# Rework of the first sequence's Fourier output stage: residual add by accumulating DMA, and reordered loads, folds and clears around it

A Trainium2 kernel in Tile, reviewed for correctness before it was run.

## The reference

~~~python
import jax, jax.numpy as jnp
from jax import lax
import numpy as np
D_MODEL = 1024
BATCH = 1
SEQ = 512
DEPTH = 2
DEC_BATCH = 1
DEC_SEQ = 512
PAST_LEN = 128
N_MIXERS = 2
N_FGROUPS = 8
F_GROUP = D_MODEL // N_FGROUPS
HEAD_DIM = 128
N_HEADS = D_MODEL // HEAD_DIM
N_KV_HEADS = 2
KV_GROUP = N_HEADS // N_KV_HEADS
QKV_DIM = (N_HEADS + 2 * N_KV_HEADS) * HEAD_DIM
AXIS_DIM = HEAD_DIM // 2
ROPE_THETA = 10000.0
GRID_W = 64
Q_BLOCK = 128
D_FF = 4 * D_MODEL
EPS = 1e-6
kernel_name = "fourier_gqa_axial_hybrid_encoder"
def rms_norm(x, g):
    x32 = x.astype(jnp.float32)
    y = x32 * lax.rsqrt(jnp.mean(x32 * x32, axis=-1, keepdims=True) + EPS)
    return (y * g.astype(jnp.float32)).astype(x.dtype)
def fourier_mix(h, w_out):
    B, S, _ = h.shape
    hg = h.astype(jnp.float32).reshape(B, S, N_FGROUPS, F_GROUP)
    f = jnp.fft.fft2(hg, axes=(1, 3), norm="ortho").real
    f = f.reshape(B, S, D_MODEL).astype(h.dtype)
    return f @ w_out
def axial_angles(S):
    rows = S // GRID_W
    row = jnp.repeat(jnp.arange(rows, dtype=jnp.float32), GRID_W)
    col = jnp.tile(jnp.arange(GRID_W, dtype=jnp.float32), rows)
    inv = ROPE_THETA ** (-jnp.arange(0, AXIS_DIM, 2, dtype=jnp.float32) / AXIS_DIM)
    return row[:, None] * inv[None, :], col[:, None] * inv[None, :]
def rope_1d(x, ang):
    c = jnp.cos(ang)[:, None, :]
    s = jnp.sin(ang)[:, None, :]
    x1, x2 = jnp.split(x, 2, axis=-1)
    return jnp.concatenate([x1 * c - x2 * s, x2 * c + x1 * s], axis=-1)
def axial_rope(x, ang_row, ang_col):
    x32 = x.astype(jnp.float32)
    xr, xc = jnp.split(x32, 2, axis=-1)
    return jnp.concatenate([rope_1d(xr, ang_row), rope_1d(xc, ang_col)], axis=-1)
def gqa_attention(h, w_qkv, q_gain, k_gain, w_o):
    B, S, _ = h.shape
    qkv = h @ w_qkv
    q = qkv[..., : N_HEADS * HEAD_DIM].reshape(B, S, N_HEADS, HEAD_DIM)
    k = qkv[..., N_HEADS * HEAD_DIM:(N_HEADS + N_KV_HEADS) * HEAD_DIM].reshape(B, S, N_KV_HEADS, HEAD_DIM)
    v = qkv[..., (N_HEADS + N_KV_HEADS) * HEAD_DIM:].reshape(B, S, N_KV_HEADS, HEAD_DIM)
    q = rms_norm(q, q_gain)
    k = rms_norm(k, k_gain)
    ang_row, ang_col = axial_angles(S)
    q = axial_rope(q, ang_row, ang_col) * (HEAD_DIM ** -0.5)
    k = axial_rope(k, ang_row, ang_col)
    n_blk = S // Q_BLOCK
    qb = q.reshape(B, n_blk, Q_BLOCK, N_KV_HEADS, KV_GROUP, HEAD_DIM).transpose(1, 0, 2, 3, 4, 5)
    def one_block(q_blk):
        s = jnp.einsum("bqkgd,bskd->bkgqs", q_blk, k)
        p = jax.nn.softmax(s, axis=-1)
        return jnp.einsum("bkgqs,bskd->bqkgd", p.astype(v.dtype), v)
    o = lax.map(one_block, qb)
    o = o.transpose(1, 0, 2, 3, 4, 5).reshape(B, S, N_HEADS * HEAD_DIM).astype(h.dtype)
    return o @ w_o
def sq_relu_mlp(h, w_up, w_down):
    a = jnp.maximum(h @ w_up, 0)
    return (a * a) @ w_down
def trunk(x, fourier_norm, fourier_w_out, attn_norm, attn_w_qkv, attn_q_norm, attn_k_norm,
          attn_w_o, mlp_norm, mlp_w_up, mlp_w_down, final_norm):
    for i in range(DEPTH):
        j = i // N_MIXERS
        if i % N_MIXERS == 0:
            x = x + fourier_mix(rms_norm(x, fourier_norm[j]), fourier_w_out[j])
        else:
            x = x + gqa_attention(rms_norm(x, attn_norm[j]), attn_w_qkv[j], attn_q_norm[j],
                                  attn_k_norm[j], attn_w_o[j])
        x = x + sq_relu_mlp(rms_norm(x, mlp_norm[i]), mlp_w_up[i], mlp_w_down[i])
    return rms_norm(x, final_norm)
def setup_inputs(seed: int = 0) -> dict:
    key = jax.random.key(seed)
    ks = jax.random.split(key, 16)
    n_a = (DEPTH + N_MIXERS - 1) // N_MIXERS
    n_b = DEPTH // N_MIXERS
    f32 = jnp.float32
    def w(k, shape, fan_in):
        return jax.random.normal(k, shape, f32) * (fan_in ** -0.5)
    def gain(k, shape):
        return 1.0 + 0.02 * jax.random.normal(k, shape, f32)
    return {
        "x_prompt": jax.random.normal(ks[0], (BATCH, SEQ, D_MODEL), f32),
        "x_sample": jax.random.normal(ks[1], (DEC_BATCH, DEC_SEQ, D_MODEL), f32),
        "fourier_norm": gain(ks[2], (n_a, D_MODEL)),
        "fourier_w_out": w(ks[3], (n_a, D_MODEL, D_MODEL), D_MODEL),
        "attn_norm": gain(ks[4], (n_b, D_MODEL)),
        "attn_w_qkv": w(ks[5], (n_b, D_MODEL, QKV_DIM), D_MODEL),
        "attn_q_norm": gain(ks[6], (n_b, HEAD_DIM)),
        "attn_k_norm": gain(ks[7], (n_b, HEAD_DIM)),
        "attn_w_o": w(ks[8], (n_b, N_HEADS * HEAD_DIM, D_MODEL), N_HEADS * HEAD_DIM),
        "mlp_norm": gain(ks[9], (DEPTH, D_MODEL)),
        "mlp_w_up": w(ks[10], (DEPTH, D_MODEL, D_FF), D_MODEL),
        "mlp_w_down": w(ks[11], (DEPTH, D_FF, D_MODEL), D_FF),
        "final_norm": gain(ks[12], (D_MODEL,)),
    }
def reference(x_prompt, x_sample, fourier_norm, fourier_w_out, attn_norm, attn_w_qkv, attn_q_norm,
              attn_k_norm, attn_w_o, mlp_norm, mlp_w_up, mlp_w_down, final_norm):
    y_prompt = trunk(x_prompt, fourier_norm, fourier_w_out, attn_norm, attn_w_qkv, attn_q_norm,
                     attn_k_norm, attn_w_o, mlp_norm, mlp_w_up, mlp_w_down, final_norm)
    y_sample = trunk(x_sample, fourier_norm, fourier_w_out, attn_norm, attn_w_qkv, attn_q_norm,
                     attn_k_norm, attn_w_o, mlp_norm, mlp_w_up, mlp_w_down, final_norm)
    return (y_prompt, y_sample)
_drawn_inputs = setup_inputs
def setup_inputs(seed=0):
    import zlib
    import numpy as np
    out = dict(_drawn_inputs(seed))
    spreads = {}
    factors = {'fourier_norm': 4.252,
     'attn_norm': 8.0,
     'attn_q_norm': 8.0,
     'attn_k_norm': 8.0,
     'final_norm': 2.895}
    for name, (base, spread) in spreads.items():
        noise = np.random.default_rng([zlib.crc32(name.encode()), seed]).standard_normal(out[name].shape)
        drawn = base * np.exp(spread * noise) if base else spread * noise
        out[name] = __import__('jax').numpy.asarray(drawn.astype(out[name].dtype))
    for name, factor in factors.items():
        out[name] = (out[name] * factor).astype(out[name].dtype)
    return out
~~~

## The kernel before

This version passed the check below.

Parts that the change does not touch are left out, as marked.

~~~python
import math
from itertools import chain
from contextlib import nullcontext
import numpy as np
import concourse.bass as bass
import concourse.tile as tile
from concourse import mybir
from concourse._compat import with_exitstack
from concourse.masks import make_identity
F32 = mybir.dt.float32
F32R = mybir.dt.float32r
BF16 = mybir.dt.bfloat16
AF = mybir.ActivationFunctionType
ALU = mybir.AluOpType
AX = mybir.AxisListType
P = 128
D = 1024
S = 512
NSEQ = 2
NT = S // P
KC = D // P
DFF = 4096
NF = DFF // P
NH = 8
NKV = 2
HD = 128
EPS = 1e-6
GRID_W = 64
ROPE_THETA = 10000.0
NP = NF // 2
AHEAD = 8
PLAIN = 2
ROW, SUM = ("b11", "b21"), ("b22", "t1", "t2", "t3", "t4")
GROUPS = ((0, 4), (4, 4), (8, 4), (12, 4)), ((2, 4), (6, 4), (10, 2), (12, 4))
# ... lines 35 to 37 left out
def trunk_kernel(ctx, tc, x_in, xt_in, y_out, tables, rope, gfour, gcol, grow, gfin,
# ... lines 39 to 41 left out
    cons = ctx.enter_context(tc.tile_pool(name="cons", bufs=1))
    rawp = ctx.enter_context(tc.tile_pool(name="rawp", bufs=5))
    wp = ctx.enter_context(tc.tile_pool(name="wp", bufs=4))
    act = ctx.enter_context(tc.tile_pool(name="act", bufs=38))
    tmp = ctx.enter_context(tc.tile_pool(name="tmp", bufs=8))
    sm = ctx.enter_context(tc.tile_pool(name="sm", bufs=24))
    psp = ctx.enter_context(tc.tile_pool(name="psp", bufs=8, space=bass.MemoryType.PSUM))
    drm = ctx.enter_context(tc.tile_pool(name="drm", bufs=1, space=bass.MemoryType.DRAM))
    n_ = [0]
    def nm(s):
        n_[0] += 1
        return f"{s}_{n_[0]}"
    def slot(shape, dt):
        return act.tile(shape, dt, tag="u4", name=nm("u"))
    def tm(shape=(P, 512), dt=F32):
        return tmp.tile(list(shape), dt, tag="t2", name=nm("t"))
    def small(n=4):
        return sm.tile([P, n], F32, tag="s", name=nm("s"), padded_shape=[P, 8])
    def ps():
        return psp.tile([P, 512], F32, tag="ps", name=nm("ps"))
# ... lines 62 to 67 left out
    def split(dst_hi, dst_lo, src, eng=nc.vector):
        hi = nc.scalar.copy(dst_hi, src)
        return hi, eng.tensor_sub(dst_lo, src, f32(dst_hi))
    def behind(x, y, sync=False):
        kind = mybir.DependencyClass.Sync if sync else mybir.DependencyClass.NoSync
        tc.add_manual_dep(x.ins, y.ins.name, mybir.DependencyInfo(kind, mybir.DependencyReason.SCHED_ONLY),
                          reason="order")
# ... lines 75 to 77 left out
    def load_raw(src, shape=(P, 1024)):
        raw = rawp.tile(list(shape), F32, tag="raw", name=nm("raw"))
        nc.sync.dma_start(raw, src)
        return raw
    def own():
        w = wp.tile([P, 2, 1024], F32R, tag="w", name=nm("w"))
# ... lines 84 to 93 left out
    def load_w(src, eng=nc.vector, parts=1, home=own):
        raw = load_raw(src)
        w = home()
        for i in range(parts):
            sl = slice(i * 1024 // parts, (i + 1) * 1024 // parts)
            split(w[0][:, sl], w[1][:, sl], raw[:, sl], eng)
        return w
    def sumsq(xt, out):
        junk = tm((P, 1024), BF16)
        nc.scalar.activation(junk, xt, AF.Square, accum_out=out)
    def rsqrt(out, ss, n, inv, room=None):
        for step in rsqrt_steps(out, ss, n, inv, room=room):
# ... lines 106 to 117 left out
    def log_steps(out, ss, n, inv):
# ... lines 119 to 126 left out
        ]
    xs, acc, apart = {}, {}, {}
    def load_xs(q, src):
        for i in range(4):
            xs[q, i] = slot([P, 2, 512], F32)
            nc.sync.dma_start(xs[q, i], src[i])
    def xt(q, fo):
        return xs[q, fo // 2][:, fo % 2]
    def square(q, fo, n=512, alone=False, first=0):
        if fo == first:
            acc[q] = tm()
        s = acc[q] if fo == first else tm()
        made = nc.scalar.activation(s[:, :n], xt(q, fo)[:, :n], AF.Square)
        if alone:
            apart[q] = s
        elif fo != first:
            nc.gpsimd.tensor_add(acc[q][:, :n], acc[q][:, :n], s[:, :n])
        return made
    def sums(q, n=NT):
        o = ps()
        parts = [acc[q]] + ([apart.pop(q)] if q in apart else [])
# ... lines 148 to 151 left out
        return o[:, 0 : 2 * n : 2], o[:, 64:]
    def spread(r, n=NT):
        o, rows = ps()[:, : n * P], tm()
        for t in range(n):
            nc.tensor.transpose(o[:, t * P : (t + 1) * P], r[:, t : t + 1].broadcast_to([P, P]), ident)
        nc.scalar.copy(rows[:, : n * P], o)
        return rows
    def make_h(q, fo, g0):
        h = slot([P, 2, 512], F32R)
        split_scaled(h[:, 0], h[:, 1], xt(q, fo), gc[:, g0 + fo : g0 + fo + 1])
        return h
    park = drm.tile([NSEQ, 4, P, 2, 512], F32, name="park")
    def put_away(q, i):
        nc.sync.dma_start(park[q, i], xs[q, i])
    class Blocks:
        def __init__(self, g0):
            self.g0, self.f, self.r, self.rows, self.b = g0, {}, {}, {}, {}
        def gain(self, q, fo):
            if (q, fo // 2) not in self.f:
                self.f[q, fo // 2] = slot([P, 2, 512], F32)
            nc.scalar.activation(self.f[q, fo // 2][:, fo % 2], xt(q, fo), AF.Copy,
                                 scale=gc[:, self.g0 + fo : self.g0 + fo + 1])
        def root(self, q):
            self.r[q] = small()
            ss, room = sums(q)
            rsqrt(self.r[q][:, :NT], ss, NT, 1.0 / D, room)
        def spread(self, q):
            self.rows[q] = spread(self.r[q])
        def norm(self, q, i):
            f = self.f[q, i]
            return nc.vector.tensor_mul(f, f, self.rows[q].unsqueeze(1).broadcast_to([P, 2, 512]))
        def put(self, name, f):
            h = slot([P, 2, 512], F32R), slot([P, 2, 512], F32R)
            split(h[0], h[1], f)
            self.b.setdefault(name, []).append(h)
        def first(self, i):
            normed = self.norm(0, i)
            h = slot([P, 2, 512], F32R), slot([P, 2, 512], F32R)
            nc.scalar.copy(h[0], self.f[0, i])
            self.b.setdefault("b11" if i < 2 else "b21", []).append(h)
            return normed
# ... lines 193 to 220 left out
        def second_sums(self):
# ... lines 222 to 232 left out
                yield
            for c in range(2):
                nc.vector.tensor_sub(f[1, c], f[1, 2 + c], f[1, c])
                self.put("t3", f[1, c])
                yield
            for c in range(2):
                self.put("t1", t1[c])
                yield
            for c in range(2):
                nc.vector.tensor_sub(f[0, 2 + c], f[0, 2 + c], t2[c])
                self.put("t4", f[0, 2 + c])
                yield
            for c in range(2, 4):
                self.put("b22", f[1, c])
                yield
    xa = {}
    def load_x(q, t, queue=nc.sync):
        xa[q, t] = slot([P, D], F32)
        queue.dma_start(xa[q, t], x_in[q][t * P : (t + 1) * P, :])
    tabs, exact, nyqs = {}, [], []
    def put_nyq():
        nyqs.append(slot([P, 512], F32R))
        nc.scalar.copy(nyqs[0], exact[2][:, 334:846])
    def table(k):
        tabs[k] = slot([P, D], F32R)
        nc.gpsimd.dma_start(tabs[k][:, : tables[k].shape[-1]], tables[k])
    def exact_table(k):
        t = slot([P, D], F32)
        nc.sync.dma_start(t[:, : tables[k].shape[-1]], tables[k])
        exact.append(t)
    def w_pair(src, n, a):
        b = slot([P, D], F32)
        nc.sync.dma_start(a[:n], src[0])
        nc.sync.dma_start(b[:n], src[1])
        return a, b
    def begin():
        gr, g = slot([P, D], F32), cons.tile([P, KC], F32, name="g")
        nc.sync.dma_start(g, gfour)
        load_x(0, 0, nc.scalar)
        load_x(0, 1)
        exact_table(4)
        load_x(0, 2)
        exact_table(5)
        load_x(0, 3)
        nc.scalar.activation(one[:, :1], one[:, :1], AF.Sqrt)
        idle(ps(), 12)
        halves = []
        for i in range(2):
            o = ps()
            for k in range(4):
                c = 4 * i + k
                nc.tensor.transpose(o[:, k * P : (k + 1) * P], g[:, c : c + 1].broadcast_to([P, P]), ident)
            halves.append(o)
        return gr, halves
    one = small(1)
    nc.vector.memset(one[:, :1], 1.0)
    eps = cons.tile([P, 1], F32, name="eps")
    nc.vector.memset(eps, EPS)
    mask = cons.tile([P, 1], F32, name="mask")
    nc.vector.memset(mask, 1.0)
    nc.vector.memset(mask[0:1, :], 0.0)
    ones = cons.tile([P, 2], F32, name="ones")
    nc.vector.memset(ones, 1.0)
    ident = cons.tile([P, P], F32, name="ident")
# ... lines 297 to 303 left out
    def ft(i):
        return tabs[3][:, :512].rearrange("p (a b) -> p a b", a=2)[:, i]
    ee, oo, ny, parts = {}, {}, {}, []
    def eights(x, n):
        return x[:, 0:512:64].unsqueeze(1).broadcast_to([P, n, 8])
    def nyq_tiles(n):
        t = sm.tile([P, n, 2, 4, 8], F32, tag="ny", name=nm("ny"), bufs=2, padded_shape=[P, 2, 2, 4, 8])
# ... lines 311 to 316 left out
    def put_sums(k, s):
        nc.scalar.copy(parts[k][2][:, :, 1:], s.unsqueeze(1).unsqueeze(1).broadcast_to([P, 2, 3, 8]))
    class Front:
        def __init__(self, q, c):
# ... lines 321 to 326 left out
            self.xg, self.p, self.m = [None] * 2, [None] * 2, [None] * 2
        def squares(self, i):
            sumsq(xa[self.q, 2 * self.c + i], self.ss[:, i : i + 1])
        def root(self, i, a, b):
            for step in self.apart[i][a:b]:
                step()
        def gain(self, i, k=None, o=None):
            if self.xg[i] is None:
                self.xg[i] = slot([P, D], F32)
            sl = slice(0, D) if k is None else slice(k * 512, k * 512 + 512)
            nc.vector.tensor_mul(self.xg[i][:, sl], xa[self.q, 2 * self.c + i][:, sl], gr[:, sl] if o is None else o)
        def plus(self, i):
            self.p[i] = tm()
            nc.vector.tensor_add(self.p[i], self.xg[i][:, :512], self.xg[i][:, 512:])
        def plus_there(self, i):
            self.p[i] = self.xg[i][:, :512]
            nc.gpsimd.dma_start(self.p[i], self.xg[i][:, 512:], accum_op=ALU.add)
        def minus(self, i):
            self.m[i] = tm()
            nc.vector.tensor_sub(self.m[i], self.xg[i][:, :512], self.xg[i][:, 512:])
        def chain(self, a, b):
            for step in self.steps[a:b]:
                step()
            if b == 6 and self.c == 0 and self.q:
                self.rm = small(1)
                nc.gpsimd.tensor_mul(self.rm[:, :1], self.r[:, 1:2], mask)
        def scale(self, some=slice(0, 2)):
            for x in (self.m[0], self.p[0])[some]:
                nc.scalar.activation(x, x, AF.Copy, scale=self.r[:, 0:1])
        def table(self, i):
            t = exact[i][:, :514]
            nc.scalar.activation(t, t, AF.Copy, scale=self.r[:, i : i + 1])
        def low(self, i):
            if i == 0:
                self.n = nyq_tiles(2)
            nc.scalar.copy(self.n[i][:, :, 0], eights(self.m[i], 2))
            parts.append((self.p[i], self.m[i], self.n[i]))
        def combine(self):
            (p1, p2), (m1, m2), r, w = self.p, self.m, self.r, 8
            stt = nc.vector.scalar_tensor_tensor
            if self.q == 0:
                n, = nyq_tiles(1)
                stt(n[:, :, 0], eights(m2, 2), r[:, 1:2], eights(m1, 2), ALU.mult, ALU.add)
                stt(m2, m2, r[:, 1:2], m1, ALU.mult, ALU.subtract)
                stt(p1, p2, r[:, 1:2], p1, ALU.mult, ALU.add)
                parts.append((p1, m2, n))
                return
            n = sm.tile([P, 2, 64], F32R, tag="ny", name=nm("ny"), bufs=2)
            nc.gpsimd.memset(f32(n), 0.0)
            n32 = sm.tile([P, 16], F32, tag="n32", name=nm("n32"), bufs=2)
            twice = n.rearrange("p i (r w c) -> p i w r c", r=2, w=4)
            rr = r[:, 1:2]
            if self.c == 0:
                rr, w = self.rm[:, :1], 16
                nc.vector.tensor_scalar(n32[:, 8:16], m2[:, 0:512:64], r[:, 1:2], None, ALU.mult)
            stt(n32[:, 0:8], m2[:, 0:512:64], rr, m1[:, 0:512:64], ALU.mult, ALU.add)
            stt(p1, p2, rr, p1, ALU.mult, ALU.add)
            stt(m2, m2, r[:, 1:2], m1, ALU.mult, ALU.subtract)
            src = n32[:, :w].rearrange("p (w c) -> p w c", c=8).unsqueeze(2).broadcast_to([P, w // 8, 2, 8])
            split(twice[:, 0, : w // 8], twice[:, 1, : w // 8], src)
            ny[self.q, self.c] = n
        def split_hi(self):
            h = [slot([P, 2, 512], F32R) for _ in range(2)]
            ee[self.q, self.c], oo[self.q, self.c] = h
            for x, y in zip(h, (self.p[0], self.m[1])):
                nc.scalar.copy(x[:, 0], y)
        def split_lo(self):
            for x, y in ((ee, self.p[0]), (oo, self.m[1])):
                x = x[self.q, self.c]
                nc.vector.tensor_sub(x[:, 1], y, f32(x[:, 0]))
        def split_even(self):
            e = slot([P, 2, 512], F32R)
            split(e[:, 0], e[:, 1], self.p[0])
            ee[self.q, self.c] = e
        def split_odd(self):
            o = slot([P, 2, 512], F32R)
            if self.c == 0:
                nc.scalar.activation(self.m[1][0:1, :], self.p[1][0:1, :], AF.Copy, scale=self.r[0:1, 1:2])
            split(o[:, 0], o[:, 1], self.m[1])
            oo[self.q, self.c] = o
        def split(self):
            self.split_even()
            self.split_odd()
    def seq_even(o, lhs, alt, c):
# ... lines 411 to 420 left out
    def seq_nyq(q, c, o):
        seq_even(o[0:40, :258], [ny[q, c][:, i, 0:40] for i in range(2)],
                 [ny[q, 0][:, i, 8:48] for i in range(2)], c)
    def seq_part(q, j, c, o, v):
        js = slice(j * P, (j + 1) * P)
        seq_even(o[:, :258], [ee[q, c][:, i, js] for i in range(2)],
                 [oo[q, 0][:, i, js] for i in range(2)], c)
        cs = slice(c * 256, (c + 1) * 256)
        mm3(v[:, :256], oo[q, c][:, 0, js], oo[q, c][:, 1, js],
            sinT()[:, 0, cs], sinT()[:, 1, cs], c == 0, c == 1)
    def seq_evac(q, o, v):
        if q == 0:
            t = slot([P, 514], F32)
            nc.scalar.copy(t[:, :258], o[:, :258])
            nc.scalar.copy(t[:, 258:], v[:, :256])
            return t[:, :258], t[:, 258:]
        a, b = slot([P, 2, 258], F32R), tm((P, 2, 256), F32R)
# ... lines 438 to 441 left out
    def feat_nyq(u, j):
        nyt = nyqs[0][:, j * P : (j + 1) * P]
        nc.tensor.matmul(u[:, :258], nyt, an, start=False, stop=True)
    def feat_split(q, j, u, v):
        t = slot([P, 2, 512], F32R)
# ... lines 447 to 449 left out
    def feat_stage(q, j, a, b, an, en):
        u, v = ps(), ps()
        pick = slice(6 - 2 * j, 54 - 2 * j)
        mm3(u[:, :258], ft(0)[:, 0:P], ft(1)[:, 0:P], a[:, 0], a[:, 1], True, False)
        feat_nyq(u, j)
        mm3(v[:, :256], ft(0)[:, P:], ft(1)[:, P:], b[:, 0], b[:, 1], True, True)
        ent = tabs[2][:, 516:594][:, pick]
        nc.tensor.matmul(en[0:48, :258], ent, a[:, 0], start=j == 0, stop=False)
        nc.tensor.matmul(en[0:48, :258], ent, a[:, 1], start=False, stop=j == 3)
        feat_split(q, j, u, v)
    def feat_exact(a, b):
        u, v = ps(), ps()
        nc.tensor.matmul(v[:, :256], ftX[:, P:], b, start=True, stop=True)
        nc.tensor.matmul(u[:, :258], ftX[:, :P], a, start=True, stop=False)
        return u, v
    def nyq_out(q, en):
        t = slot([P, 258], F32R)[0:48]
        nc.scalar.copy(t, en[0:48, :258])
        nc.vector.tensor_sub(t[32:48], en[32:48, :258], f32(t[32:48]))
        un[q] = t
    an = slot([P, 258], F32R)
    nc.gpsimd.memset(f32(an), 0.0)
    def idle(o, n, zero=None):
        w, alone = (filler, True) if zero is None else (zero, False)
        for _ in range(n):
            nc.tensor.matmul(o[:, :256], w, filler.unsqueeze(1).broadcast_to([P, 2, P]), start=alone, stop=alone)
    def put_an(on):
        nc.scalar.copy(an[0:40], on[0:40, :258])
        nc.vector.tensor_sub(an[32:40], on[32:40, :258], f32(an[32:40]))
    def put_low(on):
# ... lines 480 to 527 left out
            exact_nyq(k, on)
        put_an(on)
        put_low(on)
        hook("an", 0)
        o = [feat_exact(*ab[j]) for j in range(2)]
        for j in range(4):
            feat_nyq(o[j][0], j)
            feat_split(0, j, *o[j])
            hook("feat", j)
            if 0 < j < 3:
                o.append(feat_exact(*ab[j + 1]))
    we, wo = {}, []
    class Fold:
        def __init__(self, j):
            self.j = j
            a = rawp.tile([P, D], F32, tag="raw", name=nm("raw")) if j < 3 else slot([P, D], F32)
            self.a, self.b = w_pair(w_four[:, j], P, a)
        def minus(self):
            nc.vector.tensor_sub(self.b, self.a, self.b)
            nc.gpsimd.dma_start(self.a, w_four[1, self.j], accum_op=ALU.add)
        def odd_hi(self):
            self.o = lent()
            nc.scalar.copy(self.o[0], self.b)
        def odd_lo(self):
            nc.vector.tensor_sub(self.o[1], self.b, f32(self.o[0]))
            wo.append(self.o)
        def odd(self):
            self.odd_hi()
            self.odd_lo()
        def even_hi(self):
            self.w = own()
            nc.scalar.copy(self.w[0], self.a)
        def even_lo(self):
            nc.vector.tensor_sub(self.w[1], self.a, f32(self.w[0]))
            we[self.j] = self.w
    class FoldNyq:
        def __init__(self):
            self.w = slot([P, D], F32R)[0:56]
            nc.gpsimd.memset(f32(self.w), 0.0)
            self.d = drm.tile([2, 8, D], F32, name="nyq")
        def load(self):
            self.h = slot([P, 4, 64], F32R)
            nc.sync.dma_start(f32(self.h[:, 2:]), w_nyq)
            h, ab = self.h, f32(self.h[:, 2:])
            nc.gpsimd.tensor_sub(ab[:, 0], ab[:, 0], ab[:, 1])
            nc.gpsimd.tensor_copy(h[:, 0], ab[:, 0])
            nc.gpsimd.tensor_sub(h[:, 1], ab[:, 0], f32(h[:, 0]))
            nc.gpsimd.dma_start(self.d.rearrange("i a (b f) -> (a b) i f", b=16), f32(h[:, :2]))
        def fetch(self):
            for r, i in ((8, 0), (16, 1), (40, 0)):
                nc.gpsimd.dma_start(f32(self.w[r : r + 8]), self.d[i])
    def outs(q, fos, ws, c0, n, extra=None):
        o = [ps()[:, :n] for _ in fos]
# ... lines 581 to 587 left out
        if extra is not None:
            for i, fo in enumerate(fos):
                nc.tensor.matmul(o[i], lhs(extra[0], fo), extra[1], start=False, stop=True)
        return o
    def even_outs(q, fos):
        return outs(q, fos, we, 0, 258, (wn.w[: 48 if q else 56], un[q]))
    def odd_outs(q, fos):
        return outs(q, fos, wo, 256, 256)
    def even_add(q, fo, o):
        x = xt(q, fo)
        nc.vector.tensor_add(x[:, :257], o[:, :257], x[:, :257])
        nc.vector.tensor_add(x[:, 257:], o[:, 1:256], x[:, 257:])
    def odd_add(q, fo, o):
        x = xt(q, fo)
        nc.vector.tensor_add(x[:, 1:256], o[:, 1:256], x[:, 1:256])
        nc.vector.tensor_sub(x[:, 257:], x[:, 257:], o[:, 1:256])
    def odd_put(q, fo, o):
        x = xt(q, fo)
        nc.scalar.copy(x[:, 1:256], o[:, 1:256])
        nc.scalar.activation(x[:, 257:], o[:, 1:256], AF.Copy, scale=-1.0)
    def even_put(q, fo, o):
        x = xt(q, fo)
        both = x.rearrange("p (h n) -> p h n", h=2)
        nc.vector.tensor_add(both[:, :, 1:], o[:, 1:256].unsqueeze(1).broadcast_to([P, 2, 255]), both[:, :, 1:])
        nc.scalar.copy(x[:, 0:257:256], o[:, 0:257:256])
    def add_input(q, i):
        nc.gpsimd.dma_start(xs[q, i], xt_in[q][i], accum_op=ALU.add)
    ET = mybir.EngineType
    with tc.manual_schedule(engines={ET.PE, ET.Activation, ET.DVE, ET.Pool, ET.SP}):
        gr, halves_gr = begin()
        gc = cons.tile([P, 4 * KC], F32, name="gc")
        cosX = [exact[0][:, :258], exact[1][:, :258], exact[0][:, 514:772]]
        sinX = [exact[0][:, 258:514], exact[1][:, 258:514], exact[1][:, 514:770]]
        f0, f1, wn = Front(0, 0), Front(0, 1), FoldNyq()
        g0, g1 = [Front(1, c) for c in range(2)]
        idle(ps(), 23)
        f0.squares(0)
        f0.gain(0, 0, halves_gr[0])
        f0.root(0, 0, 2)
        nc.scalar.copy(gr[:, :512], halves_gr[0])
        f0.gain(0, 1, halves_gr[1])
        nc.scalar.copy(gr[:, 512:], halves_gr[1])
        f0.root(0, 2, 6)
        f0.table(0)
        f0.plus(0)
        f0.minus(0)
        f0.squares(1)
        wn.load()
        fold = [Fold(0)]
        exact_table(6)
        fold += [Fold(j) for j in range(1, 4)]
        for t in range(NT):
            load_x(1, t)
        nc.sync.dma_start(gc, gcol)
        f0.gain(1)
        f0.root(1, 0, 3)
        f1.squares(0)
        f0.plus(1)
        f0.root(1, 3, 4)
        f0.minus(1)
        f0.root(1, 4, 6)
        f0.table(1)
        f1.squares(1)
        f1.chain(1, 2)
        f0.low(0)
        f0.low(1)
        ftX = exact[2][:, :256]
        f1.gain(0)
        f1.minus(0)
        f1.gain(1)
        sums3 = []
        def mid():
            f1.chain(0, 1)
            f1.chain(2, 3)
            f1.plus(0)
            f1.chain(3, 4)
            f1.minus(1)
            f1.chain(4, 6)
            f1.scale()
            put_nyq()
            f1.plus(1)
            f1.combine()
            sums3.extend(odd_sums(k) for k in range(3))
        def hook0(at, j):
            if at == "seq":
                if j == 1:
                    for k in range(3):
                        put_sums(k, sums3[k])
                elif j == 3:
                    for f in fold[:3]:
                        f.minus()
                    fold[0].odd_hi()
            elif at == "an":
                fold[0].odd_lo()
            elif j == 1:
                fold[1].odd_hi()
            elif j == 2:
                fold[1].odd_lo()
            elif j == 3:
                fold[3].minus()
                wn.fetch()
                g0.squares(0)
                fold[2].odd()
                g0.squares(1)
                g0.chain(1, 2)
                fold[3].odd()
        transform_exact(mid, hook0)
        for i in range(4):
            xs[0, i] = slot([P, 2, 512], F32)
        o = odd_outs(0, range(KC))
        g0.chain(0, 1)
        g0.gain(0)
        g0.chain(2, 3)
        g0.minus(0)
        g0.plus_there(0)
        for j in range(4):
            fold[j].even_hi()
        g0.chain(3, 4)
        fold[0].even_lo()
        g0.chain(4, 5)
        fold[1].even_lo()
        g0.chain(5, 6)
        g0.gain(1)
        fold[2].even_lo()
        fold[3].even_lo()
        g0.minus(1)
        g0.plus_there(1)
        odd_put(0, 0, o[0])
        g0.scale(slice(0, 1))
        odd_put(0, 1, o[1])
        g1.squares(0)
        odd_put(0, 2, o[2])
        g0.scale(slice(1, 2))
        g1.squares(1)
        g1.chain(1, 2)
        g1.gain(0)
        g1.minus(0)
        g1.plus_there(0)
        for fo in range(3, 8):
            odd_put(0, fo, o[fo])
        def even(fo):
            even_put(0, fo, even_outs(0, [fo])[0])
            if fo % 2:
                add_input(0, fo // 2)
        even(0)
        g1.gain(1)
        g1.minus(1)
        g1.plus_there(1)
        for k in range(4):
            table(k)
        even(1)
        g0.combine()
        g1.chain(0, 1)
        g1.chain(2, 3)
        even(2)
        g1.chain(3, 4)
        g0.split_even()
        g1.chain(4, 5)
        g0.split_odd()
        g1.chain(5, 6)
        g1.scale(slice(0, 1))
        even(3)
        g1.scale(slice(1, 2))
        even(4)
        g1.combine()
        g1.split_hi()
        even(5)
        g1.split_lo()
        even(6)
        even(7)
        put_away(0, 2)
        load_xs(1, xt_in[1])
        raws = [load_raw(w_up[0, 2 * p]) for p in range(4)]
        blocks = Blocks(0)
        def hook1(at, j):
            if at == "seq":
                if j < 3:
                    square(0, j)
            else:
                square(0, 3 + j)
                if j == 3:
                    square(0, 7)
        transform(1, hook1)
        for fo in range(KC):
            e, = even_outs(1, [fo])
            even_add(1, fo, e)
            if fo < 4:
                for i in range(2 * fo, 2 * fo + 2):
                    blocks.gain(0, i)
                if fo != 2:
                    put_away(0, fo)
# ... lines 779 to 787 left out
        def gain1(fo):
            blocks.gain(1, fo)
            if fo % 2:
                put_away(1, fo // 2)
# ... lines 792 to 808 left out
    def project(q, fo, ws, parts, n=512):
        o, fs, x = ps(), slice(fo * P, (fo + 1) * P), xt(q, fo)
        for k in range(len(parts)):
            w, a = ws[k], parts[k]
            mm3(o[:, :n], w[0][:, fs], w[1][:, fs], a[0][:, :n], a[1][:, :n], k == 0, k == len(parts) - 1)
        nc.vector.tensor_add(x[:, :n], o[:, :n], x[:, :n])
    spill = [{op: [drm.tile([n, P, 512], F32, name=f"spill_{l}_{op}_{g}") for g, (_, n) in enumerate(GROUPS[l])]
              for op in ROW + SUM} for l in range(2)]
    plain = [drm.tile([P, 2, 512], F32, name=f"plain_{f}") for f in range(2 * PLAIN)]
    def product(o, w, h, first=True):
        n = len(h)
        for k in range(n):
            sl = slice(k * P, (k + 1) * P)
            for i, (x, y) in enumerate(((0, 0), (0, 1), (1, 0))):
                nc.tensor.matmul(o, w[x][:, sl], h[k][y], start=first and k + i == 0,
                                 stop=k == n - 1 and i == 2, skip_group_check=not first)
    wo_added = []
    def first_product(l, blocks, rows, ahead):
        b = blocks.operand
        def put(op, p, src, queue):
            for g, (p0, n) in enumerate(GROUPS[l]):
                if p0 <= p < p0 + n:
                    (nc.scalar if op in ("b11", "b21", "b22") else queue).dma_start(spill[l][op][g][p - p0], src)
        def squares(t, src):
            nc.scalar.activation(t, src, AF.Relu)
            nc.scalar.activation(t, t, AF.Square)
        class Pair:
# ... lines 836 to 841 left out
            def first(self):
                self.t = slot([P, 2, 512], F32)
                self.o = ps()
                product(self.o, self.row[0], b("b11"))
                nc.scalar.copy(self.t[:, 0], self.o)
            def second(self):
                product(self.o, self.row[1], b("b21"), False)
                squares(self.t[:, 1], self.o)
            def load_sums(self):
                if self.p < AHEAD:
                    self.load()
                self.r1 = load_raw(w_up[l, 2 * self.p + 1])
            def sums_13(self):
                raw, r1 = self.raw, self.r1
                a11, a21, a22 = raw[:, :512], r1[:, :512], r1[:, 512:]
                self.s = rawp.tile([P, 1024], F32, tag="raw", name=nm("raw"))
# ... lines 858 to 873 left out
            def rest(self, nxt, fill=iter(())):
# ... lines 875 to 890 left out
                nc.vector.tensor_add(u3, od, u3)
                squares(u3, u3)
                if nxt and not self.p:
                    nxt.sums_13()
# ... lines 895 to 900 left out
                nc.vector.tensor_add(v, oc, u2)
                squares(v, v)
                if nxt:
                    nxt.sum_4()
# ... lines 905 to 909 left out
                nc.vector.tensor_add(t[:, 0], od, u2)
                squares(t[:, 0], t[:, 0])
                return t[:, 1], t[:, 0], v, u3
            def out(self, b11, b12, b21, b22, eng=nc.gpsimd, queue=nc.sync):
                p = self.p
                if l and p < PLAIN:
# ... lines 916 to 924 left out
                for op, x in (("b11", b11), ("b21", b21), ("b22", b22), ("t1", t[:, 0]), ("t2", t[:, 1]),
                              ("t3", b12), ("t4", t4)):
                    put(op, p, x, queue)
        todo = blocks.second_sums()
        pairs = [Pair(p) for p in range(NP)]
        for p in range(AHEAD):
# ... lines 931 to 935 left out
            else:
                pair.load()
                pair.split_row()
                if p == 3 and wo_added:
                    behind(pair.low, wo_added[0])
            pair.first()
            if p == 3:
# ... lines 943 to 969 left out
        for p, pair in enumerate(pairs[:-1]):
# ... lines 971 to 978 left out
            if p == NP - 3:
                next(ahead)
            pair.out(*done, queue=nc.sync if p < NP - 2 else nc.gpsimd)
        with tc.manual_schedule(engines={ET.DVE, ET.SP, ET.PE}):
            done = pairs[-1].rest(None, ahead)
# ... lines 984 to 987 left out
    def second_product(l, blocks, rows, late=lambda: None, ready=lambda m: None):
        e, new = [], [True] * 4
        there, owed = set(), []
        def fetch(op, g, n):
            h = []
            for k in range(0, n, 2):
                hi, lo = slot([P, 2, 512], F32R), slot([P, 2, 512], F32R)
                nc.sync.dma_start(f32(lo), spill[l][op][g][k : k + 2].rearrange("n p f -> p n f"))
                h.append((hi, lo))
            return h
        def put(op, h):
            made = [split(hi, lo, f32(lo))[1] for hi, lo in h]
            b[op] = b.get(op, []) + [(hi[:, i], lo[:, i]) for hi, lo in h for i in range(2)]
            return made
        def add(x, o):
            return nc.vector.tensor_add(x, o, x)
        def add_e(m, o):
            x = nc.scalar.copy(e[m], o) if new[m] else add(e[m], o)
            new[m] = False
            return x
        def residual(q, m):
            if (q, m) not in there:
                xs[q, m] = slot([P, 2, 512], F32)
                nc.sync.dma_start(xs[q, m], park[q, m])
                there.add((q, m))
            return xs[q, m]
        early, rows_early, there_later = {}, {}, []
        def row_raw(m, g, n):
# ... lines 1016 to 1018 left out
        def sums_raw(m, g, n):
# ... lines 1020 to 1022 left out
            s = rawp.tile([P, 2, n * P], F32, tag="raw", name=nm("raw"))
            nc.sync.dma_start(s[:, 1], w[:, 1])
            nc.gpsimd.dma_start(s[:, 1], w[:, 3], accum_op=ALU.add)
            return [s] + [load_raw(w[:, i : i + 2], (P, 2, n * P)) for i in (0, 2)]
# ... lines 1027 to 1218 left out
    def token_scale(q):
        r = sm.tile([P, NT], F32, tag="rs", name=nm("rs"), bufs=2)
# ... lines 1221 to 1239 left out
    rraw = rawp.tile([P, 2, NT, HD], F32, tag="raw", name=nm("raw"))
# ... lines 1241 to 1259 left out
    def head_squares(raw, h0, n, ss, scale=1.0):
        junk = tm((P, n * HD), BF16)
        for h in range(h0, h0 + n):
            nc.scalar.activation(junk[:, (h - h0) * HD : (h - h0 + 1) * HD], raw[:, h * HD : (h + 1) * HD],
                                 AF.Square, scale=scale, accum_out=ss[:, h : h + 1])
    def norm_rope(raw, nh, table, ts, outs, ss=None, step=None, eng=nc.vector, scale=None):
        n = nh * len(ts)
        step = nh if step is None else step
# ... lines 1268 to 1354 left out
    kept = [drm.tile([4, P, 2, 512], F32, name=f"kept_{m}") for m in range(4)]
    def load_parts(m):
        r = [rawp.tile([P, 1024], F32R, tag="raw", name=nm("raw")) for _ in range(2)]
# ... lines 1358 to 1390 left out
    def load_kept():
# ... lines 1392 to 1397 left out
        else:
            t = wp.tile([P, 2, 1024], F32R, tag="w", name=nm("w"))
# ... lines 1400 to 1600 left out
    gf = rawp.tile([P, D], F32, tag="raw", name="gf")
# ... lines 1602 to 1615 left out
    class OutT:
        def __init__(self, q, n):
            self.q, self.n, self.r, self.y = q, n, small(n), []
        def gain(self, fo):
            if fo % 2 == 0:
                self.y.append(slot([P, 2, self.n * P], F32))
# ... lines 1622 to 1639 left out
    with tc.manual_schedule(engines={ET.PE, ET.Activation, ET.DVE, ET.Pool, ET.SP}):
# ... lines 1641 to 1668 left out
        def add(x, o, c0, c1):
            nc.vector.tensor_add(x[:, c0:c1], o, x[:, c0:c1])
        def gain(x, y, i):
            sl = slice(i * 512, i * 512 + 512)
            nc.vector.tensor_mul(y[:, sl], x[:, sl], gf[:, sl])
# ... lines 1674 to 1717 left out
TOK = np.concatenate([np.arange(128), [256], np.arange(511, 384, -1),
                      np.arange(128, 256), np.arange(384, 256, -1)])
TOKT = np.concatenate([np.arange(257), np.arange(511, 256, -1)])
_D0 = np.arange(8)[:, None] * 128
FEA = np.concatenate([(_D0 + np.arange(64)).reshape(-1),
                      (_D0 + np.concatenate([[64], np.arange(127, 64, -1)])).reshape(-1)])
def _constants():
# ... lines 1725 to 1763 left out
    col = np.tile(np.arange(GRID_W, dtype=f), S // GRID_W)
# ... lines 1765 to 1775 left out
def kernel(**inputs):
# ... lines 1777 to 1830 left out
    ap = {k: nc.dram_tensor(k, v.shape, mybir.dt.from_np(v.dtype), kind="ExternalInput").ap()
          for k, v in arrays.items()}
    outs = [nc.dram_tensor(n, s, F32, kind="ExternalOutput").ap()
# ... lines 1834 to 1850 left out
~~~

## The change

The change takes work off VectorE in the window between the two sequence transforms. Even outputs are evacuated by ScalarE into a staging tile and folded into the residual by accumulating DMAs, and the input is accumulated as soon as the odd halves are in place. The zero fills of the Nyquist tiles move ahead of `combine`, and all four weight folds start together. The last two input tiles of the second sequence are held back until a fold step is done, so that earlier transfers get the DMA engines.

~~~diff
--- before.py
+++ after.py
@@ -247,9 +247,9 @@
                 yield
     xa = {}
     def load_x(q, t, queue=nc.sync):
         xa[q, t] = slot([P, D], F32)
-        queue.dma_start(xa[q, t], x_in[q][t * P : (t + 1) * P, :])
+        return queue.dma_start(xa[q, t], x_in[q][t * P : (t + 1) * P, :])
     tabs, exact, nyqs = {}, [], []
     def put_nyq():
         nyqs.append(slot([P, 512], F32R))
         nc.scalar.copy(nyqs[0], exact[2][:, 334:846])
@@ -348,9 +348,9 @@
             for step in self.steps[a:b]:
                 step()
             if b == 6 and self.c == 0 and self.q:
                 self.rm = small(1)
-                nc.gpsimd.tensor_mul(self.rm[:, :1], self.r[:, 1:2], mask)
+                nc.vector.tensor_mul(self.rm[:, :1], self.r[:, 1:2], mask)
         def scale(self, some=slice(0, 2)):
             for x in (self.m[0], self.p[0])[some]:
                 nc.scalar.activation(x, x, AF.Copy, scale=self.r[:, 0:1])
         def table(self, i):
@@ -370,10 +370,9 @@
                 stt(m2, m2, r[:, 1:2], m1, ALU.mult, ALU.subtract)
                 stt(p1, p2, r[:, 1:2], p1, ALU.mult, ALU.add)
                 parts.append((p1, m2, n))
                 return
-            n = sm.tile([P, 2, 64], F32R, tag="ny", name=nm("ny"), bufs=2)
-            nc.gpsimd.memset(f32(n), 0.0)
+            n = self.n
             n32 = sm.tile([P, 16], F32, tag="n32", name=nm("n32"), bufs=2)
             twice = n.rearrange("p i (r w c) -> p i w r c", r=2, w=4)
             rr = r[:, 1:2]
             if self.c == 0:
@@ -384,8 +383,11 @@
             stt(m2, m2, r[:, 1:2], m1, ALU.mult, ALU.subtract)
             src = n32[:, :w].rearrange("p (w c) -> p w c", c=8).unsqueeze(2).broadcast_to([P, w // 8, 2, 8])
             split(twice[:, 0, : w // 8], twice[:, 1, : w // 8], src)
             ny[self.q, self.c] = n
+        def clear(self):
+            self.n = sm.tile([P, 2, 64], F32R, tag="ny", name=nm("ny"), bufs=2)
+            nc.gpsimd.memset(f32(self.n), 0.0)
         def split_hi(self):
             h = [slot([P, 2, 512], F32R) for _ in range(2)]
             ee[self.q, self.c], oo[self.q, self.c] = h
             for x, y in zip(h, (self.p[0], self.m[1])):
@@ -542,16 +544,17 @@
             self.j = j
             a = rawp.tile([P, D], F32, tag="raw", name=nm("raw")) if j < 3 else slot([P, D], F32)
             self.a, self.b = w_pair(w_four[:, j], P, a)
         def minus(self):
-            nc.vector.tensor_sub(self.b, self.a, self.b)
+            made = nc.vector.tensor_sub(self.b, self.a, self.b)
             nc.gpsimd.dma_start(self.a, w_four[1, self.j], accum_op=ALU.add)
+            return made
         def odd_hi(self):
             self.o = lent()
             nc.scalar.copy(self.o[0], self.b)
         def odd_lo(self):
-            nc.vector.tensor_sub(self.o[1], self.b, f32(self.o[0]))
             wo.append(self.o)
+            return nc.vector.tensor_sub(self.o[1], self.b, f32(self.o[0]))
         def odd(self):
             self.odd_hi()
             self.odd_lo()
         def even_hi(self):
@@ -604,13 +607,20 @@
     def odd_put(q, fo, o):
         x = xt(q, fo)
         nc.scalar.copy(x[:, 1:256], o[:, 1:256])
         nc.scalar.activation(x[:, 257:], o[:, 1:256], AF.Copy, scale=-1.0)
+    even_part = {}
     def even_put(q, fo, o):
-        x = xt(q, fo)
-        both = x.rearrange("p (h n) -> p h n", h=2)
-        nc.vector.tensor_add(both[:, :, 1:], o[:, 1:256].unsqueeze(1).broadcast_to([P, 2, 255]), both[:, :, 1:])
-        nc.scalar.copy(x[:, 0:257:256], o[:, 0:257:256])
+        if fo % 2 == 0:
+            even_part[fo // 2] = slot([P, 2, 512], F32)
+        nc.scalar.copy(even_part[fo // 2][:, fo % 2, :257], o[:, :257])
+    def add_even(q, i):
+        x, e = xs[q, i], even_part[i]
+        both = x.rearrange("p f (h n) -> p f h n", h=2)
+        for h in range(2):
+            n = slice(1 - h, 256)
+            d = both[:, :, h, n] if h == 0 else both[:, :, h, 1:]
+            nc.gpsimd.dma_start(d, e[:, :, n] if h == 0 else e[:, :, 1:256], accum_op=ALU.add)
     def add_input(q, i):
         nc.gpsimd.dma_start(xs[q, i], xt_in[q][i], accum_op=ALU.add)
     ET = mybir.EngineType
     with tc.manual_schedule(engines={ET.PE, ET.Activation, ET.DVE, ET.Pool, ET.SP}):
@@ -635,10 +645,9 @@
         wn.load()
         fold = [Fold(0)]
         exact_table(6)
         fold += [Fold(j) for j in range(1, 4)]
-        for t in range(NT):
-            load_x(1, t)
+        late_x = [load_x(1, t) for t in range(NT)][2:]
         nc.sync.dma_start(gc, gcol)
         f0.gain(1)
         f0.root(1, 0, 3)
         f1.squares(0)
@@ -673,26 +682,25 @@
                 if j == 1:
                     for k in range(3):
                         put_sums(k, sums3[k])
                 elif j == 3:
-                    for f in fold[:3]:
+                    for f in fold:
                         f.minus()
                     fold[0].odd_hi()
             elif at == "an":
                 fold[0].odd_lo()
-            elif j == 1:
+            elif j == 3:
+                g0.squares(0)
                 fold[1].odd_hi()
-            elif j == 2:
-                fold[1].odd_lo()
-            elif j == 3:
-                fold[3].minus()
-                wn.fetch()
-                g0.squares(0)
+                behind(late_x[0], fold[1].odd_lo(), sync=True)
                 fold[2].odd()
                 g0.squares(1)
                 g0.chain(1, 2)
                 fold[3].odd()
         transform_exact(mid, hook0)
+        wn.fetch()
+        for x in (g0, g1):
+            x.clear()
         for i in range(4):
             xs[0, i] = slot([P, 2, 512], F32)
         o = odd_outs(0, range(KC))
         g0.chain(0, 1)
@@ -706,56 +714,63 @@
         fold[0].even_lo()
         g0.chain(4, 5)
         fold[1].even_lo()
         g0.chain(5, 6)
-        g0.gain(1)
         fold[2].even_lo()
         fold[3].even_lo()
+        for fo in range(2):
+            odd_put(0, fo, o[fo])
+        add_input(0, 0)
+        g0.gain(1)
+        g0.scale(slice(0, 1))
         g0.minus(1)
         g0.plus_there(1)
-        odd_put(0, 0, o[0])
-        g0.scale(slice(0, 1))
-        odd_put(0, 1, o[1])
+        for fo in range(2, 4):
+            odd_put(0, fo, o[fo])
+        add_input(0, 1)
+        g0.scale(slice(1, 2))
         g1.squares(0)
-        odd_put(0, 2, o[2])
-        g0.scale(slice(1, 2))
-        g1.squares(1)
-        g1.chain(1, 2)
         g1.gain(0)
         g1.minus(0)
         g1.plus_there(0)
-        for fo in range(3, 8):
+        for k in range(4):
+            table(k)
+        for fo in range(4, 6):
+            odd_put(0, fo, o[fo])
+        g1.squares(1)
+        g1.chain(1, 2)
+        g1.gain(1)
+        g1.minus(1)
+        g1.plus_there(1)
+        for fo in range(6, 8):
             odd_put(0, fo, o[fo])
         def even(fo):
             even_put(0, fo, even_outs(0, [fo])[0])
-            if fo % 2:
-                add_input(0, fo // 2)
-        even(0)
-        g1.gain(1)
-        g1.minus(1)
-        g1.plus_there(1)
-        for k in range(4):
-            table(k)
-        even(1)
+        for fo in range(3):
+            even(fo)
+        for i in range(2, 4):
+            add_input(0, i)
         g0.combine()
         g1.chain(0, 1)
         g1.chain(2, 3)
-        even(2)
+        g0.split_even()
         g1.chain(3, 4)
-        g0.split_even()
-        g1.chain(4, 5)
         g0.split_odd()
-        g1.chain(5, 6)
+        g1.chain(4, 6)
+        even(3)
+        for i in range(2):
+            add_even(0, i)
         g1.scale(slice(0, 1))
-        even(3)
         g1.scale(slice(1, 2))
         even(4)
         g1.combine()
         g1.split_hi()
         even(5)
+        add_even(0, 2)
         g1.split_lo()
         even(6)
         even(7)
+        add_even(0, 3)
         put_away(0, 2)
         load_xs(1, xt_in[1])
         raws = [load_raw(w_up[0, 2 * p]) for p in range(4)]
         blocks = Blocks(0)
~~~

## The check

The check is the build for the chip, then a run in the instruction-level simulator with its race detector on. The run must end, and the outputs must be finite and agree with the reference within bounds. The ways it can end:

A. it passes
B. a data race: two accesses to the same memory (SBUF, PSUM or DRAM) that nothing orders, a PSUM bank conflict among them
C. a semaphore race: a wait that different increments can meet, or an increment or clear that is not ordered with a wait and can change what the wait sees
D. deadlock or hang: instructions wait on each other for ever, whether the build finds the cycle, the simulator stops, or the run times out
E. NaN or inf turns up in an output or on the way
F. wrong values: finite, but they differ from the reference by more than the check allows
G. a read of memory that was never written or still holds another tile's data, or an access out of bounds
H. the build refuses the kernel: no space, an operand or instruction that the hardware rules do not allow, or a check of the builder such as low-precision accumulation
I. the chip stops the program with an error

## The review, before the run

**1. The held-back load (least trust).** `behind(late_x[0], fold[1].odd_lo(), sync=True)` makes the DMA of `load_x(1, 2)` wait for a VectorE subtract.
- The DMA is written before `f0.gain(1)`. The subtract is written in `hook0("feat", 3)`, near the end of `transform_exact`. The edge therefore runs from an earlier instruction to a much later one, so code order is no longer a valid schedule.
- SP order alone closes no cycle. Behind the held DMA sit `load_x(1, 3)` and the `gc` load. `g0.squares` reads only `xa[1, 0]` and `xa[1, 1]`, and no visible line before the subtract reads `gc`.
- Slots do close one. `xa[1, 2]` is a `u4` tile, and its first write is this DMA. Tiles of one tag are first written in code order.
- The next `u4` tiles are `xa[1, 3]`, then `self.xg[1]` in `f0.gain(1)`, then, among others, the tiles of `f1.gain`, `put_nyq`, `seq_evac` and `feat_split`. None may take a slot before `xa[1, 2]` does.
- `f0.gain(1)` is a VectorE multiply, and VectorE is in `manual_schedule`, so it precedes `fold[1].odd_lo()`.
- The cycle: load waits for `odd_lo`, `odd_lo` follows `f0.gain(1)`, and `f0.gain(1)` waits for the load's slot. Free slots among the 38 do not help. The build should find this.

**2. Columns 0 and 256 of `xs[0, i]`.** This is a second fault, reached only if the build succeeds.
- The old `even_put` filled both columns with `nc.scalar.copy(x[:, 0:257:256], ...)`. That line is gone.
- `odd_put` writes only `1:256` and `257:`. `add_input(0, 0)` then accumulates over the whole tile, so it reads two columns per half that this tile never wrote.
- `add_even` does not repair it. For `h == 0`, `n = slice(1, 256)`. For `h == 1` it writes `1:`. Columns 0 and 256 of `even_part` are copied but never added.
- The tile sits in a recycled slot or in fresh NaN bytes, so the run would stop on a stale or unwritten read. Otherwise two tokens would be wrong.

**3. Accumulating DMAs on the same bytes.** `add_input` and `add_even` both read and write `xs[0, i]`. The Trainium skill's "DMA: Bandwidth & Descriptors" page says such DMAs lose updates unless the later one waits for the earlier one's completion. They touch one tracked tile, so the wait is generated. The two `h` halves are disjoint. Safe.

**4. Nyquist tiles.** Tag `ny` has two buffers, first used by `f0.low` and `f1.combine`. `clear()` runs after `transform_exact`, which holds the PE reads of the old pair. `combine` reads `self.n` after the memset. Safe.

**5. `rm` on VectorE.** Same operands, and tracked. Safe.

**6. Folds.** `minus` reads `a` and `b` before the DMA accumulates into `a`. `fold[3].minus` only moves earlier. `wo.append` before the subtract changes Python order only, and the list order 0..3 holds. Safe.

**7. `wn.fetch` later.** `wn.w` is first read by `even_outs`, which is written after it. Safe.

**8. Slot count.** Near the tables, the live `u4` tiles come to roughly 31 to 33 of 38, counting `xs` 4, `tabs` 4, features 4, lent weights about 8 and gained inputs 4. Four `even_part` tiles arrive on top of these. No shortage by count.

**9. PSUM.** Banks are evacuated through the same `ps()` ring. ScalarE now does the read of `o[:, :257]`, which lies inside the 258 written columns. Safe.

The backward edge is met at build, before any run can reach the unwritten columns. The main doubt is whether the slot order is enforced this strictly across engines. If it is not, the stale read is next.

Chances: A 3%, B 2%, C 1%, D 50%, E 9%, F 4%, G 25%, H 5%, I 1%.

Forecast: D.

## The result

The version deadlocked.

~~~text
DeadlockException: Deadlock detected!
  line 1850, in kernel: with _tile.TileContext(nc) as tc:
~~~

## The repair

A later version passed the same check. Against the failing version:

~~~diff
--- before.py
+++ after.py
@@ -609,23 +609,20 @@
         nc.scalar.copy(x[:, 1:256], o[:, 1:256])
         nc.scalar.activation(x[:, 257:], o[:, 1:256], AF.Copy, scale=-1.0)
     even_part = {}
     def even_put(q, fo, o):
         if fo % 2 == 0:
             even_part[fo // 2] = slot([P, 2, 512], F32)
         nc.scalar.copy(even_part[fo // 2][:, fo % 2, :257], o[:, :257])
     def add_even(q, i):
         x, e = xs[q, i], even_part[i]
-        both = x.rearrange("p f (h n) -> p f h n", h=2)
-        for h in range(2):
-            n = slice(1 - h, 256)
-            d = both[:, :, h, n] if h == 0 else both[:, :, h, 1:]
-            nc.gpsimd.dma_start(d, e[:, :, n] if h == 0 else e[:, :, 1:256], accum_op=ALU.add)
+        nc.gpsimd.dma_start(x[:, :, :257], e[:, :, :257], accum_op=ALU.add)
+        nc.gpsimd.dma_start(x[:, :, 257:], e[:, :, 1:256], accum_op=ALU.add)
     def add_input(q, i):
         nc.gpsimd.dma_start(xs[q, i], xt_in[q][i], accum_op=ALU.add)
     ET = mybir.EngineType
     with tc.manual_schedule(engines={ET.PE, ET.Activation, ET.DVE, ET.Pool, ET.SP}):
         gr, halves_gr = begin()
         gc = cons.tile([P, 4 * KC], F32, name="gc")
         cosX = [exact[0][:, :258], exact[1][:, :258], exact[0][:, 514:772]]
         sinX = [exact[0][:, 258:514], exact[1][:, 258:514], exact[1][:, 514:770]]
         f0, f1, wn = Front(0, 0), Front(0, 1), FoldNyq()
@@ -640,19 +637,20 @@
         f0.root(0, 2, 6)
         f0.table(0)
         f0.plus(0)
         f0.minus(0)
         f0.squares(1)
         wn.load()
         fold = [Fold(0)]
         exact_table(6)
         fold += [Fold(j) for j in range(1, 4)]
-        late_x = [load_x(1, t) for t in range(NT)][2:]
+        for t in range(2):
+            load_x(1, t)
         nc.sync.dma_start(gc, gcol)
         f0.gain(1)
         f0.root(1, 0, 3)
         f1.squares(0)
         f0.plus(1)
         f0.root(1, 3, 4)
         f0.minus(1)
         f0.root(1, 4, 6)
         f0.table(1)
@@ -685,29 +683,32 @@
                 elif j == 3:
                     for f in fold:
                         f.minus()
                     fold[0].odd_hi()
             elif at == "an":
                 fold[0].odd_lo()
             elif j == 3:
                 g0.squares(0)
                 fold[1].odd_hi()
-                behind(late_x[0], fold[1].odd_lo(), sync=True)
+                low = fold[1].odd_lo()
+                for t in range(2, NT):
+                    behind(load_x(1, t), low, sync=True)
                 fold[2].odd()
                 g0.squares(1)
                 g0.chain(1, 2)
                 fold[3].odd()
         transform_exact(mid, hook0)
         wn.fetch()
         for x in (g0, g1):
             x.clear()
         for i in range(4):
             xs[0, i] = slot([P, 2, 512], F32)
+            nc.gpsimd.memset(xs[0, i][:, :, 0:257:256], 0.0)
         o = odd_outs(0, range(KC))
         g0.chain(0, 1)
         g0.gain(0)
         g0.chain(2, 3)
         g0.minus(0)
         g0.plus_there(0)
         for j in range(4):
             fold[j].even_hi()
         g0.chain(3, 4)
~~~

## Which parts matter

Each of these was run through the same check:

- only the part of the repair at lines 618 to 622 (from `both = x.rearrange("p f (h n) -> p f h n", h=2)`) of the failing version: deadlocked, as before
- only the part of the repair at lines 694 to 694 (from `behind(late_x[0], fold[1].odd_lo(), sync=True)`) of the failing version: read memory that it had not written, or went out of bounds ("RuntimeError: Attempt to read data for sbuf tensor u_120_444 (id: 110) accessed memory that's potentially conflicting with /   - u_10_112 (line 55, id: 20)")
- only the part of the repair at lines 705 to 705 (from `o = odd_outs(0, range(KC))`) of the failing version: deadlocked, as before
- the repair without its part at lines 618 to 622 (from `both = x.rearrange("p f (h n) -> p f h n", h=2)`) of the failing version: gave wrong values ("output 0 (1, 512, 1024): relative error 1.368e-01 (under 2e-2 is asked for); farthest at (0, 256, 617): -7.4190673828125 for 6.732052803039551 / output 1 (1, 512, 1024): relative error 9.027e-06 (under 2e-2 is asked for); farthest at (0, 346, 400): -1.7395249605178833 for -1.7398653030395508")
- the repair without its part at lines 649 to 649 (from `late_x = [load_x(1, t) for t in range(NT)][2:]`) of the failing version: passed the check
- the repair without its part at lines 705 to 705 (from `o = odd_outs(0, range(KC))`) of the failing version: read memory that it had not written, or went out of bounds ("RuntimeError: Attempt to read data for sbuf tensor u_118_440 (id: 108) accessed memory that's potentially conflicting with /   - u_10_112 (line 55, id: 20)")

## Why

**The deadlock.** The line is `behind(late_x[0], fold[1].odd_lo(), sync=True)`. It makes one instruction wait for another that stands much later in the code. In code order:

1. `late_x = [load_x(1, t) for t in range(NT)][2:]` writes the load of `xa[1, 2]`. This load is the waiter, and it is the first write of a `u4` tile.
2. `f0.gain(1)` follows. `self.xg[1]` is still `None`, so it takes another `u4` tile by `slot([P, D], F32)`, and its first write is a `nc.vector.tensor_mul`.
3. `fold[1].odd_lo()`, a `nc.vector.tensor_sub`, comes last, in `hook0` at `"feat"`, `j == 3`. This is what the load waits for.

The edge holds 1 until 3 is done. VectorE is in `manual_schedule`, so 2 precedes 3. Tiles of one tag are first written in code order, so 2 must follow 1. The three form a ring, and no number of free slots opens it. The build reports `DeadlockException: Deadlock detected!` on leaving the `TileContext`.

**What removes it.** The hunk at line 694 does. It takes `low = fold[1].odd_lo()` first and then writes `behind(load_x(1, t), low, sync=True)` for `t` of 2 and 3. The load now stands after the subtract in code, so the edge agrees with slot order and engine order. With this hunk alone the deadlock was gone. With only the `add_even` hunk, or only the memset hunk, it stayed. This is a cure: the delay is kept and the ring is not.

The hunk at line 649, which drops the early loads of tiles 2 and 3, is not needed. The repair without it passed. There the two tiles are loaded early without an edge and again late, and `xa` keeps the late ones. Writing the loads early did no harm; the edge from an early load to a late subtract did.

**Two further faults behind the deadlock.** The old `even_put` filled columns 0 and 256 of `xs` with `nc.scalar.copy(x[:, 0:257:256], o[:, 0:257:256])`, and the change drops that line.

- *Unwritten columns.* `odd_put` writes `1:256` and `257:`, and `add_input` then accumulates over the whole tile. Line 694 alone stopped with "Attempt to read data for sbuf tensor u_120_444". The repair without its memset stopped on u_118_440. Both conflict with u_10_112. The memset of `0:257:256` removes this.
- *Unadded columns.* The failing `add_even` adds only 1 to 255 and 257 to 511. The repair without its new `add_even` gave a relative error of 1.368e-01 on output 0, farthest at token 256, which `TOKT` puts in column 256. Output 1 stayed at 9.027e-06. The new form adds `:257` from `e[:, :, :257]` and `257:` from `e[:, :, 1:256]`, which covers all 512 columns.

The memset without the new `add_even` only turns the bad read into wrong values. Together they are a cure: zero, plus input, plus even part.

**No part in it.** `rm` on VectorE, `clear`, the later `wn.fetch` and the earlier `fold[3].minus` stand unchanged in the version that passed.

**Not settled.** The message names no instruction. That slot order closes the ring follows from the rule and the code; whether a left-out line closes another through the SP queue is not shown. A held early load under a tag of its own was not run.

## On a chip

The deadlock stops the build, so no program reaches a chip, and the slot order that closes the ring is the builder's; nothing shown says what the edge alone would do there. The fault behind it would do harm by the code: the accumulating DMA would add the input to whatever columns 0 and 256 held, and the even part would never be added to them.

## The review in hindsight

The review was right in letter and cause. The step that decided it was comparing code positions: "The edge therefore runs from an earlier instruction to a much later one". It then closed the ring with `f0.gain(1)`, a `u4` tile first written on VectorE between the two, instead of stopping at SP order, which it had found harmless in the lines it could see. It also saw that free slots do not help. The run with line 694 alone, which moves the edge, bears out that the edge was the cause.

Its second point was borne out as well. It traced columns 0 and 256 through `odd_put`, `add_input` and `add_even`, and predicted a stale or unwritten read first and wrong tokens otherwise. The runs without the memset and without the new `add_even` gave the stale read and the wrong values, with the largest error at token 256.

It gave D only 50%, because it doubted "whether the slot order is enforced this strictly across engines". There is no real flaw in the reasoning.

## What to carry to other kernels

When a manual dependency is added, compare where its two instructions stand in the code. If the waiter is written first, look between the two for a tile of the waiter's tag that is first written on the awaited instruction's in-order engine; here, moving the waiter below the awaited instruction kept the delay and removed the ring. When a plain write is replaced by an accumulating DMA, list the columns that each remaining writer and adder covers: here one gap gave both an unwritten read and a missing term. A deadlock at build hides what lies behind it, so go on reading after finding one.
